# A change to a kernel

A Trainium2 kernel in raw Bass. Each change is traced through the code before it is run; then its result is given, and at the end why.

## The inputs

From the reference program:

~~~python
D_MODEL = 1024
BATCH = 1
SEQ = 256
DEPTH = 1
D_MIX = D_MODEL
D_ATTN = D_MIX // 2
HEAD_DIM_ATTN = 64
N_HEADS_ATTN = D_ATTN // HEAD_DIM_ATTN
D_MLSTM = D_MIX - D_ATTN
HEAD_DIM_MLSTM = 128
N_HEADS_MLSTM = D_MLSTM // HEAD_DIM_MLSTM
IN_SPLITS = (D_ATTN, 2 * D_ATTN, 3 * D_ATTN, 3 * D_ATTN + D_MLSTM, 3 * D_ATTN + 2 * D_MLSTM,
             3 * D_ATTN + 3 * D_MLSTM, 3 * D_ATTN + 3 * D_MLSTM + N_HEADS_MLSTM)
D_IN = 3 * D_ATTN + 3 * D_MLSTM + 2 * N_HEADS_MLSTM
DILATED_BRANCHES = ((128, 1), (512, 4), (2048, 16))
MAX_WINDOW = 2048
Q_BLOCK = 128
CONV_K = 4
MLSTM_CHUNK = 64
N_EXPERTS = 32
TOP_K = 4
D_FF = D_MODEL
SWIGLU_LIMIT = 7.0
SWIGLU_ALPHA = 1.702
EXPERT_BLOCK = 128
EPS = 1e-6
kernel_name = 'hybrid_dilated_attn_mlstm_moe'
_drawn_inputs = setup_inputs
def setup_inputs(seed: int = 0) -> dict:
    key = jax.random.key(seed)
    ks = jax.random.split(key, 20)
    def nrm(k, shape, scale):
        return scale * jax.random.normal(k, shape, jnp.float32)
    L = DEPTH
    return {
        'x': nrm(ks[0], (BATCH, SEQ, D_MODEL), 1.0),
        'norm1_g': 1.0 + nrm(ks[1], (L, D_MODEL), 0.1),
        'w_in': nrm(ks[2], (L, D_MODEL, D_IN), D_MODEL ** -0.5),
        'q_norm_g': 1.0 + nrm(ks[3], (L, HEAD_DIM_ATTN), 0.1),
        'k_norm_g': 1.0 + nrm(ks[4], (L, HEAD_DIM_ATTN), 0.1),
        'conv_w': nrm(ks[5], (L, CONV_K, D_MLSTM), CONV_K ** -0.5),
        'conv_b': nrm(ks[6], (L, D_MLSTM), 0.02),
        'w_mq': nrm(ks[7], (L, N_HEADS_MLSTM, HEAD_DIM_MLSTM, HEAD_DIM_MLSTM), HEAD_DIM_MLSTM ** -0.5),
        'w_mk': nrm(ks[8], (L, N_HEADS_MLSTM, HEAD_DIM_MLSTM, HEAD_DIM_MLSTM), HEAD_DIM_MLSTM ** -0.5),
        'b_igate': nrm(ks[9], (L, N_HEADS_MLSTM), 0.1),
        'b_fgate': jnp.linspace(3.0, 6.0, N_HEADS_MLSTM)[None, :] + nrm(ks[10], (L, N_HEADS_MLSTM), 0.1),
        'mh_norm_g': 1.0 + nrm(ks[11], (L, N_HEADS_MLSTM, HEAD_DIM_MLSTM), 0.1),
        'w_out': nrm(ks[12], (L, D_MIX, D_MODEL), D_MIX ** -0.5),
        'norm2_g': 1.0 + nrm(ks[13], (L, D_MODEL), 0.1),
        'w_router': nrm(ks[14], (L, D_MODEL, N_EXPERTS), D_MODEL ** -0.5),
        'b_router': nrm(ks[15], (L, N_EXPERTS), 0.01),
        'w_gate_up': nrm(ks[16], (L, N_EXPERTS, D_MODEL, 2 * D_FF), D_MODEL ** -0.5),
        'b_gate_up': nrm(ks[17], (L, N_EXPERTS, 2 * D_FF), 0.02),
        'w_down': nrm(ks[18], (L, N_EXPERTS, D_FF, D_MODEL), D_FF ** -0.5),
        'b_down': nrm(ks[19], (L, N_EXPERTS, D_MODEL), 0.02),
    }
def setup_inputs(seed=0):
    import zlib
    import numpy as np
    out = dict(_drawn_inputs(seed))
    spreads = {}
    factors = {'b_igate': 64.0, 'b_gate_up': 5.54, 'b_down': 6.461}
    for name, (base, spread) in spreads.items():
        noise = np.random.default_rng([zlib.crc32(name.encode()), seed]).standard_normal(out[name].shape)
        drawn = base * np.exp(spread * noise) if base else spread * noise
        out[name] = __import__('jax').numpy.asarray(drawn.astype(out[name].dtype))
    for name, factor in factors.items():
        out[name] = (out[name] * factor).astype(out[name].dtype)
    return out
~~~

## The kernel

This version passes the check below. Parts that the changes do not touch are left out, as marked.

~~~python
from contextlib import ExitStack
import numpy as np
import concourse.bass as bass
from concourse import mybir
F32 = mybir.dt.float32
BF16 = mybir.dt.bfloat16
I32 = mybir.dt.int32
U32 = mybir.dt.uint32
ALU = mybir.AluOpType
ACT = mybir.ActivationFunctionType
AX = mybir.AxisListType
P = 128
SEQ = 256
D = 1024
T = SEQ // P
KD = D // P
HALF = D // 2
BANK = 512
HA, DA = 8, 64
HM, DM = 4, 128
TAPS = 4
NE, TOPK = 32, 4
FF = D
CAP = 64
ACC = (2, 3, 4, 5)
TURN = (0, 1, 6, 7)
RUN = 2
DRUN = 4
GUN = KD // RUN
# ... lines 30 to 32 left out
PIECE = RUN * 2 * FF
# ... lines 34 to 37 left out
TINT = (1, 0)
ROUNDS = SEQ // CAP
LIMIT, ALPHA = 7.0, 1.702
EPS = 1e-6
MASKED = -1e30
# ... lines 43 to 49 stand in the diff
    dist = np.concatenate([p - np.arange(P)[None], p + P - np.arange(SEQ)[None]], 1)
    count = np.zeros(dist.shape)
    for window, dil in ((128, 1), (512, 4), (2048, 16)):
        count += (dist >= 0) & (dist <= window) & (dist % dil == 0)
# ... lines 54 to 56 left out
def tint(n):
    return TINT[(n - 1) % LAP]
# ... lines 59 to 69 left out
def layer_kernel(nc, x, norm1_g, w_in, q_norm_g, k_norm_g, conv_w, conv_b, w_mq, w_mk, b_igate, b_fgate,
                 mh_norm_g, w_out, norm2_g, w_router, b_router, w_gate_up, b_gate_up, w_down, b_down,
                 attn_bias, out):
    with ExitStack() as ctx:
        def sb(name, shape, dt=F32):
            return ctx.enter_context(nc.sbuf_tensor(name, shape, dt))
        def sem(name):
            return ctx.enter_context(nc.semaphore(name))
# ... lines 78 to 84 left out
        half = 4 * PIECE
        place = [half]
        def in_second_half(words):
            at = place[0]
# ... lines 89 to 106 left out
        xres = sb("xres", [P, T, D])
# ... lines 108 to 115 left out
        sq_x = attn_tmp[:, 0:D]
        ht = ring[:, 11 * PIECE:11 * PIECE + KD * SEQ].rearrange("p (k n) -> p k n", k=KD)
        mix_flat = ring[:, 11 * PIECE + KD * SEQ:12 * PIECE]
        mix_t = mix_flat.rearrange("p (k n) -> p k n", k=KD)
# ... lines 120 to 126 stand in the diff
        xe_t = xe_flat[:, :].rearrange("p (k n) -> p k n", k=KD)
        last_t = xe_flat[:, :]
# ... lines 129 to 135 stand in the diff
        gate_buf = sb("gate_c", [P, BANK])
        gate_c = gate_buf[:, :]
        wif = gate_buf[:, 0:KD * 2 * HM].rearrange("p (k n) -> p k n", k=KD)
        vec_r = gate_buf[0:ROWS, KD * 2 * HM:KD * 2 * HM + P]
# ... lines 140 to 145 stand in the diff
        squares = sig_buf[:, :]
        up_buf = sb("up_c", [P, BANK])
        up_c = up_buf[:, :]
        wr = up_buf[:, 0:KD * NE].rearrange("p (k n) -> p k n", k=KD)
        br = up_buf[:, KD * NE:KD * NE + NE]
        eps = sb("eps", [P, 1])
        qkg = sb("qkg", [P, 2])
        ident = sb("ident", [P, P])
        ones = sb("ones", [P, P])
        before = s_sb[:, 0, 0:P]
        slot = sb("slot", [P, 2 * CAP])
        expert_no = sb("expert_no", [P, NE])
# ... lines 158 to 163 stand in the diff
        ssqk, rsqk = (small[:, i * 2 * T * HA:(i + 1) * 2 * T * HA].rearrange("p (s t h) -> p s t h", s=2, t=T) for i in range(2))
        mx, nmx, den, rden = (small[:, 64 + i * HA * T:64 + (i + 1) * HA * T].rearrange("p (h t) -> p h t", h=HA) for i in range(4))
        acol = small[:, 128:128 + 2 * T * HM].rearrange("p (s t h) -> p s t h", s=2, t=T)
        em, dm, rm, ssm, rsm = (small[:, 144 + i * T * HM:144 + (i + 1) * T * HM].rearrange("p (t h) -> p t h", t=T) for i in range(5))
        ss2h = sb("ss2h", [P, T, 2])
        ss2 = sb("ss2", [P, T])
        rs2 = sb("rs2", [P, T])
        lg, mask = (sig_buf[:, i * T * NE:(i + 1) * T * NE].rearrange("p (t e) -> p t e", t=T) for i in range(2))
        top_v = sig_buf[:, 2 * T * NE:2 * T * NE + T * 8].rearrange("p (t e) -> p t e", t=T)
        top_i = sb("top_i", [P, T, 8], U32)
        nv0 = sb("nv0", [P, T])
        gate4 = sb("gate4", [P, T, TOPK])
        gsum = sb("gsum", [P, T])
        gate = sb("gate", [P, T, NE])
        pos = sb("pos", [P, T, NE])
        pmax = sb("pmax", [P, 1])
        pm1 = sb("pm1", [1, 1])
        flag = sb("flag", [1, 1], I32)
        bank = [ctx.enter_context(nc.psum_tensor(f"bank{i}", [P, BANK], F32)) for i in range(8)]
# ... lines 183 to 193 left out
        ld_bdn = sem("ld_bdn")
        ld_piece = [sem(f"ld_piece{s}") for s in range(PIECES)]
        ld_last = sem("ld_last")
        ld_g2 = sem("ld_g2")
        ld_brow = [sem(f"ld_brow{i}") for i in range(len(TINT))]
        pool_step = sem("pool_step")
        consts = sem("consts")
# ... lines 201 to 267 left out
        x1_rs = sem("x1_rs")
        ss2_sum = sem("ss2_sum")
        wr_ready = sem("wr_ready")
# ... lines 271 to 276 stand in the diff
        eq_ready = sem("eq_ready")
        top_ready = sem("top_ready")
        top_exp = sem("top_exp")
        mask_ready = sem("mask_ready")
        gates_ready = sem("gates_ready")
        ranks = sem("ranks")
        gate_turned = sem("gate_turned")
        bank6_read = sem("bank6_read")
        pmax_ready = sem("pmax_ready")
        pmax_turned = sem("pmax_turned")
# ... lines 287 to 292 stand in the diff
        xr_turned = sem("xr_turned")
        xe_ready = sem("xe_ready")
        gu_used = sem("gu_used")
        brow_used = sem("brow_used")
# ... lines 297 to 318 left out
        def _(sp):
# ... lines 320 to 322 left out
            def load_brow(e, u):
                sp.dma_start(brow[0:97:32, u, :], b_gate_up[0, e, :].rearrange("(i n) -> i n", n=BANK)).then_inc(ld_brow[u], 16)
# ... lines 325 to 333 left out
            for t in range(T):
                sp.dma_start(xres[:, t, :], x[0, t * P:(t + 1) * P, :]).then_inc(ld_x[t], 16)
# ... lines 336 to 353 left out
            sp.dma_start(wr[:, :, :], w_router[0].rearrange("(k p) n -> p k n", p=P)).then_inc(ld_wr, 16)
            sp.dma_start(br[:, :], b_router[0:1, :].broadcast_to([P, NE])).then_inc(ld_wr, 16)
            sp.dma_start(g2_run[:, :].rearrange("p (q j) -> p q j", j=RUN),
                         norm2_g[0].rearrange("(q p j) -> p q j", p=P, j=RUN)).then_inc(ld_g2, 16)
# ... lines 358 to 368 left out
            load_brow(0, tint(0))
            load_brow(1, tint(1))
            sp.wait_ge(m_num, HM)
            load_gu(1, 0, 6)
            load_gu(1, 1, 7)
            sp.wait_ge(half_mixed, 1)
            load_gu(1, 2, 8)
# ... lines 376 to 385 stand in the diff
                m, was = LOAD_ORDER[at]
                if was >= GUN:
                    return d_used, DN * base + DN * m + was - GUN + 1
                return gu_used, GUN * base + GUN * m + was + 1
            def next_gu(base, far, n):
                sp.wait_ge(brow_used, base + far + n - 1)
                load_brow(far + n, tint(n))
                for h in range(GUN):
                    used, count = free_of(base, n, h)
                    sp.wait_ge(used, count + (GUN if used is gu_used else DN) * far)
                    load_gu(far + n, h, piece_of(n, h))
            def next_d(base, far, n):
                for c in range(DN):
                    used, count = free_of(base, n, GUN + c)
                    sp.wait_ge(used, count + (GUN if used is gu_used else DN) * far)
# ... lines 401 to 426 left out
            for t in range(T):
                for c in range(2):
                    sp.wait_ge(x_final, 2 * t + c + 1)
                    sp.dma_start(out[0, t * P:(t + 1) * P, c * BANK:(c + 1) * BANK],
                                 xres[:, t, c * BANK:(c + 1) * BANK]).then_inc(stored, 16)
            sp.wait_ge(stored, 16 * 2 * T)
        @block.gpsimd
        def _(pool):
            pool.memset(ident[:, :], 0.0).then_inc(pool_step, 1)
            pool.memset(ones[:, :], 1.0).then_inc(pool_step, 1)
# ... lines 437 to 440 left out
            pool.affine_select(out=ident[:, :], in_=ident[:, :], compare_op=ALU.not_equal, fill=1.0, base=0,
                               pattern=[[-1, P]], channel_multiplier=1).then_inc(consts, 1)
# ... lines 443 to 445 left out
            pool.affine_select(out=before, in_=before, compare_op=ALU.not_equal, fill=TAKEN, base=0,
                               pattern=[[-1, P]], channel_multiplier=1).then_inc(consts, 1)
            pool.tensor_copy(expert_no[:, :], expert_i).then_inc(pool_step, 1)
            pool.tensor_copy(slot[:, :], slot_i).then_inc(consts, 1)
            pool.memset(xm[:, :, 0:TAPS - 1], 0.0).then_inc(consts, 1)
            pool.memset(vm[:, :, :, DM:DM + 1], 1.0).then_inc(consts, 1)
            pool.memset(ones_r, 1.0).then_inc(consts, 1)
# ... lines 453 to 455 left out
            pool.affine_select(out=sel, in_=sel, compare_op=ALU.not_equal, fill=1.0, base=0,
                               pattern=[[-1, HM], [0, P]], channel_multiplier=1).then_inc(consts, 1)
# ... lines 458 to 463 left out
        def _(act_e):
# ... lines 465 to 467 left out
            for t in range(T):
# ... lines 469 to 471 left out
                act.activation(sq_x, xres[:, t, :], ACT.Square, accum_out=ss1[:, t:t + 1]).then_inc(x_ms, 1)
# ... lines 473 to 491 left out
            for i in range(2):
                act.wait_ge(z_xm, i + 1)
                if i == 0:
                    act.wait_ge(consts, 6)
                act.activation(xm[:, 2 * i:2 * i + 2, TAPS - 1:PADW], bank[6 + i][:, :].rearrange("p (h n) -> p h n", h=2),
                               ACT.Copy).then_inc(xm_read, 1)
# ... lines 498 to 505 left out
            for n in range(4):
                act.wait_ge(qk_turned, n + 1)
                s, i = n // 2, n % 2
                act.activation(qk_t[:, s, 2 * i:2 * i + 2, :], bank[2 + n][:, :].rearrange("p (j n) -> p j n", j=2),
                               ACT.Copy, scale=qkg[:, s:s + 1]).then_inc(qk_ready, 1)
            for t in range(T):
                act.wait_ge(z_v, t + 1)
                act.activation(v_a[:, t, :], bank[t][:, :], ACT.Copy).then_inc(v_read, 1)
            def turned_p(h):
# ... lines 515 to 517 left out
                act.activation(pt_a[:, h % 2, :], bank[4 + h % 2][:, 0:SW], ACT.Copy).then_inc(pt_ready, 1)
            def mixed_a(j):
# ... lines 520 to 522 left out
                act.activation(mix_t[:, j, :], bank[2 + j % 2][:, (j // 2) * SEQ:(j // 2 + 1) * SEQ], ACT.Copy).then_inc(mix_a, 1)
            for h in range(HA + 2):
                if h < HA:
                    act.wait_ge(s_max, h + 1)
                    for t in range(T):
                        lo, hi = (0, P) if t == 0 else (P, SW)
# ... lines 529 to 534 left out
                if h >= 2 and h % 2 == 0 and h <= 8:
                    n = h // 2 - 1
                    act.wait_ge(z_fill, n + 1)
                    if n < 2:
                        act.activation(vm[:, n, :, 0:DM], bank[n][:, :].rearrange("p (h n) -> p h n", h=HM),
                                       ACT.Copy).then_inc(fill_read, 1)
                    else:
                        act.activation(om[:, n - 2, :], bank[n - 2][:, :], ACT.Copy).then_inc(fill_read, 1)
# ... lines 543 to 549 left out
                if h in (3, 4):
                    dst = (qm_t, km_t)[h - 3]
                    for i in range(2):
                        act.wait_ge(qkm, 2 * (h - 3) + i + 1)
                        act.activation(dst[:, 2 * i:2 * i + 2, :], bank[6 + i][:, :].rearrange("p (h n) -> p h n", h=2),
                                       ACT.Copy).then_inc(qkm_read, 1)
            for h in range(HM):
                act.wait_ge(den_read, T * HM)
                for t in range(T):
                    src = bank[6 * t + h // 2][:, (h % 2) * SEQ:(h % 2) * SEQ + DM]
                    if h + t:
                        act.wait_ge(m_ss, 2 * h + t)
                    act.activation(squares[:, 0:DM], src, ACT.Square, accum_out=ssm[:, t, h:h + 1]).then_inc(m_ss, 1)
# ... lines 563 to 573 left out
            def square_x(t, c):
# ... lines 575 to 579 left out
                act.activation(squares, xres[:, t, c * BANK:(c + 1) * BANK], ACT.Square,
                               accum_out=ss2h[:, t, c:c + 1]).then_inc(x1_ss, 1)
            def rms_x(t):
                act.wait_ge(ss2_sum, t + 1)
                act.activation(rs2[:, t:t + 1], ss2[:, t:t + 1], ACT.Ln, scale=1.0 / D, bias=eps[:, 0:1]).then_inc(act_step, 1)
                act.wait_ge(act_step, 7 + t)
                act.activation(rs2[:, t:t + 1], rs2[:, t:t + 1], ACT.Exp, scale=-0.5).then_inc(x1_rs, 1)
            square_x(0, 0)
            square_x(0, 1)
            rms_x(0)
            for i in range(2):
# ... lines 591 to 599 stand in the diff
                               accum_out=gsum[:, t:t + 1]).then_inc(top_exp, 1)
# ... lines 601 to 609 stand in the diff
            def sigmoid(n):
                act.wait_ge(gate_cut, n + 1)
                act.activation(sig_g, gate_c, ACT.Sigmoid, scale=ALPHA).then_inc(sig_ready, 1)
            def turned(n, dst, src):
                act.wait_ge(act_turned, n + 1)
                act.activation(dst, src[:, :], ACT.Copy).then_inc(act_t_ready, 1)
            def down(n, src=bank[6]):
                act.wait_ge(d_used, DN * n + DN)
                act.wait_ge(y_spread, n + 1)
                act.activation(y_sb, src[:, :], ACT.Copy).then_inc(bank6_read, 1)
            def expert(n, u):
                slots(n, u, bank[6])
                sigmoid(n)
                gathered_rows(n + 1, y_sb)
# ... lines 624 to 644 left out
            with act.If(more > 0):
                with act.Fori(1, ROUNDS) as r:
                    gathered_rows(r * NE, up_c)
                    experts(r * NE)
        @block.vector
        def _(dve):
            steps = [0]
            def step(ins):
                steps[0] += 1
                ins.then_inc(dve_step, 1)
# ... lines 655 to 660 stand in the diff
            dve.wait_ge(g1_turned, 1)
            dve.tensor_copy(vec[:, R_G1:R_G1 + KD], bank[0][:, 0:KD]).then_inc(g1_ready, 1)
            dve.wait_ge(g1_ready, 1)
            for t in range(T):
                for i in range(2):
                    dve.wait_ge(x_turned, 2 * t + i + 1)
                    dve.tensor_tensor(ht[:, 4 * i:4 * i + 4, t * P:(t + 1) * P],
                                      bank[4 + 2 * t + i][:, :].rearrange("p (k n) -> p k n", k=4),
                                      vec[:, R_G1 + 4 * i:R_G1 + 4 * i + 4].unsqueeze(2).broadcast_to([P, 4, P]),
                                      ALU.mult).then_inc(h_ready, 1)
            for s in range(2):
                for t in range(T):
                    dve.wait_ge(qk_sq, 2 * s + t + 1)
                    dve.tensor_reduce(ssqk[:, s, t, :], sq[:, t, :].rearrange("p (h n) -> p h n", h=HA), AX.X,
                                      ALU.add).then_inc(qk_ms, 1)
                if s == 0:
                    continue
                for s2 in range(2):
                    dve.wait_ge(qk_rs, s2 + 1)
                    for t in range(T):
                        dve.tensor_tensor(qk_n[:, s2, t, :].rearrange("p (h n) -> p h n", h=HA),
                                          bank[2 * s2 + t][:, :].rearrange("p (h n) -> p h n", h=HA),
                                          rsqk[:, s2, t, :].unsqueeze(2).broadcast_to([P, HA, DA]),
                                          ALU.mult).then_inc(qk_norm, 1)
# ... lines 685 to 693 left out
            dve.wait_ge(consts, 6)
# ... lines 695 to 697 left out
            dve.scalar_tensor_tensor(out=rows_l, in0=rows_f, scalar=-1.0, in1=rows_f, op0=ALU.mult, op1=ALU.min).then_inc(f_neg, 1)
            dve.wait_ge(xm_read, 2)
            for j in range(TAPS):
                for h in range(HM):
# ... lines 702 to 705 left out
                    else:
                        ins = dve.scalar_tensor_tensor(out=conv[:, h, :], in0=xm[:, h, j:j + SEQ], scalar=tap,
# ... lines 708 to 710 left out
                        else:
                            ins.then_inc(conv_ready, 1)
# ... lines 713 to 725 left out
            def softmax(h):
# ... lines 727 to 731 left out
                for t in range(T):
                    lo, hi = (0, P) if t == 0 else (P, SW)
# ... lines 734 to 737 left out
                dve.tensor_scalar(nmx[:, h, :], mx[:, h, :], -1.0, None, ALU.mult).then_inc(s_max, 1)
            def normalise(h):
# ... lines 740 to 742 left out
                for t in range(T):
                    lo, hi = (0, P) if t == 0 else (P, SW)
                    dve.tensor_scalar(p_a[:, h % 2, lo:hi], p_a[:, h % 2, lo:hi], rden[:, h, t:t + 1], None,
                                      ALU.mult).then_inc(p_ready, 1)
# ... lines 747 to 753 left out
            def weighed(h):
                dve.wait_ge(m_scores, h + 1)
                dve.wait_ge(m_sel, h + 1)
                dve.scalar_tensor_tensor(out=e_m[:, h, :], in0=bank[6 + h % 2][:, 0:SW], scalar=float(DM) ** -0.5,
                                         in1=e_m[:, h, :], op0=ALU.mult, op1=ALU.mult).then_inc(m_g, 1)
            for h in range(HA + 1):
                if h < HA:
                    softmax(h)
                if h == 0:
# ... lines 763 to 766 left out
                    dve.tensor_tensor(xc, conv, sig_c, ALU.mult).then_inc(xc_ready, 1)
# ... lines 768 to 775 left out
            for h in range(HM):
                dve.wait_ge(m_num, HM)
                for t in range(T):
                    at = (h % 2) * SEQ + DM
                    dve.tensor_copy(dm[:, t, h:h + 1], bank[6 * t + h // 2][:, at:at + 1]).then_inc(den_read, 1)
# ... lines 781 to 791 left out
            dve.tensor_tensor(ssm[:, :, :], ssm[:, :, :], dm[:, :, :], ALU.mult).then_inc(m_ms, 1)
# ... lines 793 to 796 left out
            for h in range(HM):
                for t in range(T):
                    o = om[:, t, h * DM:(h + 1) * DM]
                    dve.scalar_tensor_tensor(out=o, in0=bank[6 * t + h // 2][:, (h % 2) * SEQ:(h % 2) * SEQ + DM],
                                             scalar=rm[:, t, h:h + 1], in1=o, op0=ALU.mult, op1=ALU.mult).then_inc(m_out, 1)
            def add_x(t, c):
                dve.wait_ge(mixed, 2 * t + c + 1)
                xs = xres[:, t, c * BANK:(c + 1) * BANK]
                dve.tensor_tensor(xs, bank[ACC[2 * t + c]][:, :], xs, ALU.add).then_inc(x1_ready, 1)
            def sum_x(t):
                dve.wait_ge(x1_ss, 2 * t + 2)
                dve.tensor_tensor(ss2[:, t:t + 1], ss2h[:, t, 0:1], ss2h[:, t, 1:2], ALU.add).then_inc(ss2_sum, 1)
            def turned_1(i):
                dve.wait_ge(h2_turned, 3 + i)
                dve.tensor_copy(ht[:, 4 * i:4 * i + 4, P:SEQ], bank[6 + i][:, :].rearrange("p (k n) -> p k n", k=4))\
                    .then_inc(turned_x1, 1)
            dve.wait_ge(ld_wr, 32)
            dve.tensor_tensor(wr[:, :, :], wr[:, :, :], vec[:, R_G2:R_G2 + KD].unsqueeze(2).broadcast_to([P, KD, NE]),
                              ALU.mult).then_inc(wr_ready, 1)
# ... lines 816 to 821 left out
            sum_x(1)
            turned_1(1)
            dve.engine_nop().then_inc(gu_read, 1)
# ... lines 825 to 831 stand in the diff
                dve.wait_ge(top_max, t + 1)
                dve.max_index(top_i[:, t, :], top_v[:, t, :], lg[:, t, :]).then_inc(top_found, 1)
                dve.wait_ge(top_found, t + 1)
                dve.tensor_tensor(eq[:, t], expert_no[:, :].unsqueeze(1).broadcast_to([P, TOPK, NE]),
                                  top_i[:, t, 0:TOPK].unsqueeze(2).broadcast_to([P, TOPK, NE]), ALU.is_equal).then_inc(eq_ready, 1)
# ... lines 837 to 865 stand in the diff
                    take(e + 1)
                for t in range(T):
                    ins = dve.tensor_scalar(pickg[:, t, :], slot[:, :], pos[:, t, bass.ds(e, 1)],
                                            gate[:, t, bass.ds(e, 1)], ALU.is_equal, ALU.mult)
                ins.then_inc(pickg_ready, 1)
                dve.wait_ge(gu_used, GUN * n + GUN)
                dve.tensor_scalar(gate_c, bank[0][:, :], LIMIT, None, ALU.min).then_inc(gate_cut, 1)
                dve.tensor_scalar(up_c, bank[1][:, :], LIMIT, -LIMIT, ALU.min, ALU.max).then_inc(gu_read, 1)
                dve.wait_ge(gate_cut, n + 1)
                dve.wait_ge(gu_read, n + 2)
                dve.scalar_tensor_tensor(out=up_c, in0=up_c, scalar=1.0, in1=gate_c, op0=ALU.add, op1=ALU.mult).then_inc(act_half, 1)
                dve.wait_ge(act_half, n + 1)
                dve.wait_ge(sig_ready, n + 1)
                dve.tensor_tensor(up_c, up_c, sig_g, ALU.mult).then_inc(act_ready, 1)
                if not last:
                    dve.wait_ge(xr_turned, n + 2)
# ... lines 882 to 895 stand in the diff
                settle()
                dve.tensor_scalar(flag[:, :], pm1[:, :], TAKEN + CAP, None, ALU.is_ge).then_inc(flag_ready, 1)
            experts(0, any_left)
            more = overflow(dve)
            with dve.If(more > 0):
                with dve.Fori(1, ROUNDS) as r:
                    base = r * NE
                    dve.wait_ge(pickg_ready, base)
                    dve.wait_ge(picked, base)
                    dve.tensor_scalar(pos[:, :, :], pos[:, :, :], -float(CAP), None, ALU.add).then_inc(moved, 1)
                    dve.wait_ge(moved, r)
                    take(0)
                    experts(base)
            for t in range(T):
                for c in range(2):
                    dve.wait_ge(acc_final, 2 * t + c + 1)
                    xs = xres[:, t, c * BANK:(c + 1) * BANK]
                    dve.tensor_tensor(xs, bank[ACC[2 * t + c]][:, :], xs, ALU.add).then_inc(x_final, 1)
        @block.tensor
        def _(pe):
# ... lines 916 to 918 left out
            pe.wait_ge(consts, 1)
            keep_warm(WARM[0])
            for t in range(T):
# ... lines 922 to 927 left out
                if t == 0:
                    pe.wait_ge(ld_g1, 16)
                    pe.transpose(bank[0][:, 0:KD], vec_r[R_G1:R_G1 + KD, :], ident[0:KD, 0:KD]).then_inc(g1_turned, 1)
# ... lines 931 to 956 left out
            pe.transpose(bank[5][:, 0:ROWS], vec_r, ident[0:ROWS, 0:ROWS]).then_inc(vec_turned, 1)
# ... lines 958 to 966 left out
            for s in range(2):
                for t in range(T):
                    at = s * SEQ + t * P
# ... lines 970 to 987 left out
            def score(h):
# ... lines 989 to 993 left out
                for t in range(T):
                    lo, hi = (0, P) if t == 0 else (P, SW)
# ... lines 996 to 1003 left out
            def attend(j):
# ... lines 1005 to 1011 left out
                for r in range(2):
                    at = (2 * j + r) * DA
                    pe.matmul(dst[r * DA:(r + 1) * DA, :], v_a[:, 0, at:at + DA], pt_a[:, r, 0:SEQ], start=True, stop=False,
                              skip_group_check=True)
                for r in range(2):
                    at = (2 * j + r) * DA
                    pe.matmul(dst[r * DA:(r + 1) * DA, P:SEQ], v_a[:, 1, at:at + DA], pt_a[:, r, SEQ:SW],
                              start=False, stop=True, skip_group_check=True).then_inc(o_ready, 1)
# ... lines 1020 to 1039 left out
            def m_sum(h):
# ... lines 1041 to 1043 left out
                at = (h % 2) * SEQ
# ... lines 1045 to 1049 left out
            for h in range(HA + 2):
                if h < HA:
# ... lines 1052 to 1054 left out
                    if h == 0:
                        pe.wait_ge(rows_ready, 1)
                        for s, rows in ((0, rows_i), (1, rows_l)):
                            for t in range(T):
                                at = (s * T + t) * HM
# ... lines 1060 to 1063 left out
                if h == 0:
                    pe.wait_ge(consts, 7)
# ... lines 1066 to 1106 left out
            for h in range(HM):
                for t in range(T):
                    mm = pe.transpose(bank[TURN[h]][:, t * P:(t + 1) * P], om[:, t, h * DM:(h + 1) * DM], ident[:, :])
                mm.then_inc(m_turned, 1)
            def turn_x(t, i):
                pe.wait_ge(x1_ready, 2 * t + i + 1)
                for k in range(4):
# ... lines 1114 to 1129 stand in the diff
            out_half(0, 1, range(4, KD)).then_inc(mixed, 1)
            turn_x(0, 0)
            out_half(1, 0, range(4, KD)).then_inc(mixed, 1)
            turn_x(0, 1)
# ... lines 1134 to 1153 stand in the diff
                u = tint(n)
                u_lap = TINT.count(u)
                pe.wait_ge(gu_read, base + LAP * lap + n + 1)
                pe.wait_ge(ld_brow[u], 16 * (TINT_LOADS[u] * round_no + u_lap * lap + tints_before(n)) + 16)
                for i in range(4):
                    h, c = i // 2, i % 2
# ... lines 1160 to 1188 stand in the diff
                pe.wait_ge(bank6_read, n + 2)
                for c in range(2):
                    if done and c:
                        mm.then_inc(done, 1)
                    mm = pe.matmul(bank[ACC[2 * t + c]][:, :], s_sb[c * CAP:(c + 1) * CAP, u, t * P:(t + 1) * P],
                                   y_sb[c * CAP:(c + 1) * CAP, :], start=False, stop=False, skip_group_check=True)
                if done:
# ... lines 1196 to 1207 stand in the diff
                        pe.wait_ge(ld_piece[s], 16 * (PIECE_LOADS[s] * round_no + LOADS_A_LAP * lap + loads_before(n, k // RUN)) + 16)
                    for h in range(2):
                        for c in range(2):
                            at = h * FF + c * BANK
                            mm = pe.matmul(bank[h][c * CAP:(c + 1) * CAP, :], xe_t[:, k, :], w[:, k % RUN, at:at + BANK],
                                           start=False, stop=(k == KD - 1), skip_group_check=True)
                    if k % RUN == RUN - 1:
                        mm.then_inc(gu_used, 1)
            def turn_slots(now, dst):
                pe.wait_ge(pickg_ready, now + 1)
                for t in range(T):
                    mm = pe.transpose(dst[:, t * P:(t + 1) * P], pickg[:, t, :], ident[:, :])
                mm.then_inc(slots_turned, 1)
            def turn_act(now, dst):
                pe.wait_ge(act_ready, now + 1)
                pe.wait_ge(slots_ready, now + 1)
# ... lines 1224 to 1227 left out
            def down(now, lap, n, round_no, turned, dst=bank[6], ks=range(KD)):
                pe.wait_ge(act_t_ready, now + 1)
                for k in ks:
                    s = piece_of(n, GUN + k // DRUN)
                    w = down_piece(s)
                    if k % DRUN == 0:
                        pe.wait_ge(ld_piece[s], 16 * (PIECE_LOADS[s] * round_no + LOADS_A_LAP * lap + loads_before(n, GUN + k // DRUN)) + 16)
                    if n == NE - 1 and k == KD - DRUN // 2:
                        pe.wait_ge(ld_last, 16 * round_no + 16)
                    at = (k % DRUN) * P + (k // DRUN) * CAP
                    for c in range(2):
                        mm = pe.matmul(dst[c * CAP:(c + 1) * CAP, :], turned[:, at:at + CAP], w[:, k % DRUN, c * BANK:(c + 1) * BANK],
                                       start=(k == 0), stop=(k == KD - 1), skip_group_check=True)
                    if k % DRUN == DRUN - 1:
# ... lines 1242 to 1248 stand in the diff
                    if meanwhile:
                        meanwhile(t)
                    else:
                        spread(now - 1, tint(n - 1 if n else NE - 1), t)
                gather(now + 1)
                turn_act(now, bank[6])
                turn_rows(now + 1, y_sb)
                down(now, lap, n, round_no, act_t)
            def last_two(base, round_no):
                n = NE - 2
                now = base + n
                gate_up(base, 0, n, round_no)
                pe.wait_ge(bank6_read, now + 1)
# ... lines 1262 to 1268 left out
                turn_slots(now + 1, bank[7])
                down(now, 0, n, round_no, act_t, ks=range(DRUN))
                turn_act(now + 1, bank[7])
                down(now, 0, n, round_no, act_t, ks=range(DRUN, KD))
                down(now + 1, 0, n + 1, round_no, last_t, bank[0], range(DRUN))
                for t in range(T):
                    spread(now, tint(n), t)
                down(now + 1, 0, n + 1, round_no, last_t, bank[0], range(DRUN, KD))
            def experts(base, round_no, meanwhile=None):
                expert(base, 0, 0, round_no, meanwhile)
                with pe.Fori(0, LAPS) as lap:
                    for n in range(1, 1 + LAP):
                        expert(base, lap, n, round_no)
# ... lines 1282 to 1296 stand in the diff
                with pe.Fori(1, ROUNDS) as r:
                    pe.wait_ge(bank6_read, r * NE + 1)
                    tinted(r * NE, 0, 0, r)
                    gather(r * NE)
                    turn_rows(r * NE, up_c)
                    experts(r * NE, r)
                pe.wait_ge(bank6_read, ROUNDS * NE + 1)
            for t in range(T):
                spread(NE - 1, tint(NE - 1), t, acc_final)
_INS = ['x', 'norm1_g', 'w_in', 'q_norm_g', 'k_norm_g', 'conv_w', 'conv_b', 'w_mq', 'w_mk', 'b_igate', 'b_fgate',
        'mh_norm_g', 'w_out', 'norm2_g', 'w_router', 'b_router', 'w_gate_up', 'b_gate_up', 'w_down', 'b_down']
# ... lines 1308 to 1320 left out
~~~

## The check

Each version is built for the chip and then run in the instruction-level simulator with its race detector on. The run must end, and the outputs must be finite and agree with the reference within bounds. A version can fail by a data race, a semaphore race, a deadlock, NaN or inf, wrong values, a read of memory that it has not written, or a refusal by the build. The simulator fills memory that was never written with NaN and refuses most reads of bytes that still belong to an earlier tile.

## Change 1, to the kernel above

~~~diff
--- before.py
+++ after.py
@@ -43,7 +43,7 @@
 TAKEN = 1000.0
 SW = P + SEQ
 WINS = 4
-WARM = (12, 2, 1, 1)
+WARM = (12, 2)
 R_G1, R_G2, R_MH, R_CB, R_CW, R_QG, R_KG, ROWS = 0, 8, 16, 20, 24, 40, 41, 42
 def attention_bias():
     p = np.arange(P)[:, None]
@@ -120,7 +120,7 @@
         rows_i, rows_f, rows_l, rows_b, ones_r = (mix_flat[0:HM, i * SEQ:(i + 1) * SEQ] for i in range(5))
         late = sb("late", [P, 2 * BANK])
         om = late[:, :].rearrange("p (t n) -> p t n", t=T)
-        bdn = late[0:NE, :]
+        bdn = late[:, 0:BANK]
         act_t = late[:, 0:BANK]
         y_sb = late[:, BANK:2 * BANK]
         xe_flat = sb("xe_t", [P, BANK])
@@ -129,7 +129,7 @@
         slot_i = xe_flat[:, 0:2 * CAP].bitcast(I32)
         expert_i = xe_flat[:, 2 * CAP:2 * CAP + NE].bitcast(I32)
         s_sb = sb("s_sb", [P, len(TINT), SEQ])
-        gate_t = s_sb[0:NE, 1, :]
+        gate_t = s_sb[:, 1, 0:P]
         brow = sb("brow", [P, len(TINT), BANK])
         pickg = sb("pickg", [P, T, 2 * CAP])
         pick = sb("pick", [P, T, CAP])
@@ -140,6 +140,7 @@
         if_c = gate_buf[:, P + KD * 2 * HM:P + (KD + T) * 2 * HM].rearrange("p (t s h) -> p t s h", t=T, s=2)
         eq, eqg = (gate_buf[:, i * T * TOPK * NE:(i + 1) * T * TOPK * NE].rearrange("p (t j e) -> p t j e", t=T, j=TOPK)
                    for i in range(2))
+        part_t = gate_buf[:, T * TOPK * NE:T * TOPK * NE + T * P].rearrange("p (t n) -> p t n", t=T)
         sig_buf = sb("sig_g", [P, BANK])
         sig_g = sig_buf[:, :]
         rows_a = sig_buf[0:HM, 0:SEQ]
@@ -158,6 +159,7 @@
         vec = sb("vec", [P, ROWS])
         bif = sb("bif", [HM, 2])
         g2_run = sb("g2_run", [P, KD])
+        fold = sb("fold", [P, NE])
         ss1 = sb("ss1", [P, T])
         rs1 = sb("rs1", [P, T])
         small = pickg[:, :, :].rearrange("p t n -> p (t n)")
@@ -271,6 +273,8 @@
         turned_x0 = sem("turned_x0")
         turned_x1 = sem("turned_x1")
         h2_turned = sem("h2_turned")
+        logit_parts = sem("logit_parts")
+        part_read = sem("part_read")
         logits = sem("logits")
         top_max = sem("top_max")
         top_found = sem("top_found")
@@ -287,6 +291,10 @@
         flag_ready = sem("flag_ready")
         pos_ready = sem("pos_ready")
         picked = sem("picked")
+        picked_t0 = sem("picked_t0")
+        xr_other = sem("xr_other")
+        xe_early = sem("xe_early")
+        fold_ready = sem("fold_ready")
         pickg_ready = sem("pickg_ready")
         gathered = sem("gathered")
         xr_ready = sem("xr_ready")
@@ -376,10 +384,11 @@
             sp.wait_ge(m_num, HM)
             load_gu(1, 3, 9)
             sp.wait_ge(mix_m, HM)
-            sp.dma_start(bdn, b_down[0]).then_inc(ld_bdn, 16)
+            for g in range(2 * T):
+                sp.dma_start(bdn[g * NE:(g + 1) * NE, :], b_down[0, :, (g % 2) * BANK:(g % 2 + 1) * BANK]).then_inc(ld_bdn, 16)
             sp.wait_ge(mixed, 4)
             load_d(1, 0, 10)
-            sp.wait_ge(logits, T)
+            sp.wait_ge(logit_parts, T)
             load_d(1, 1, 11)
             def free_of(base, n, k):
                 at = TURN_OF[n, k] - PIECES
@@ -591,9 +600,14 @@
                 act.wait_ge(h2_turned, i + 1)
                 act.activation(ht[:, 4 * i:4 * i + 4, 0:P], bank[i][:, :].rearrange("p (k n) -> p k n", k=4),
                                ACT.Copy).then_inc(turned_x0, 1)
+            def part_copy(t):
+                act.wait_ge(logit_parts, t + 1)
+                act.activation(part_t[:, t, :], bank[ACC[t]][:, 0:P], ACT.Copy).then_inc(part_read, 1)
             square_x(1, 0)
+            part_copy(0)
             square_x(1, 1)
             rms_x(1)
+            part_copy(1)
             for t in range(T):
                 act.wait_ge(top_ready, 1)
                 act.activation(gate4[:, t, :], top_v[:, t, 0:TOPK], ACT.Exp, bias=nv0[:, t:t + 1],
@@ -601,9 +615,10 @@
             def gathered_rows(n, dst):
                 act.wait_ge(gathered, n + 1)
                 act.activation(dst, bank[7][:, :], ACT.Copy).then_inc(xr_ready, 1)
-            gathered_rows(0, up_c)
+            act.wait_ge(gathered, 1)
+            act.activation(up_c[:, 0:SEQ], bank[7][:, 0:SEQ], ACT.Copy).then_inc(xr_ready, 1)
             act.wait_ge(gate_turned, 1)
-            act.activation(gate_t, bank[6][0:NE, 0:SEQ], ACT.Copy).then_inc(bank6_read, 1)
+            act.activation(gate_t, bank[6][:, 0:P], ACT.Copy).then_inc(bank6_read, 1)
             def slots(n, u, src):
                 act.wait_ge(slots_turned, n + 1)
                 act.activation(s_sb[:, u, :], src[:, 0:SEQ], ACT.Copy).then_inc(slots_ready, 1)
@@ -655,6 +670,8 @@
             def settle():
                 dve.wait_ge(dve_step, steps[0])
             dve.memset(eps[:, :], EPS).then_inc(eps_ready, 1)
+            dve.wait_ge(consts, 1)
+            dve.tensor_reduce(fold[:, :], ident[:, :].rearrange("p (g e) -> p e g", e=NE), AX.X, ALU.add).then_inc(fold_ready, 1)
             for t in range(T):
                 dve.wait_ge(x_rs, t + 1)
                 dve.tensor_scalar(hn[:, t, :], xres[:, t, :], rs1[:, t:t + 1], None, ALU.mult).then_inc(x_norm, 1)
@@ -825,7 +842,7 @@
             for t in range(T):
                 dve.wait_ge(logits, t + 1)
                 dve.wait_ge(x1_rs, t + 1)
-                step(dve.scalar_tensor_tensor(out=lg[:, t, :], in0=bank[ACC[t]][:, 0:NE], scalar=rs2[:, t:t + 1],
+                step(dve.scalar_tensor_tensor(out=lg[:, t, :], in0=bank[ACC[t]][:, SEQ:SEQ + NE], scalar=rs2[:, t:t + 1],
                                               in1=br, op0=ALU.mult, op1=ALU.add))
                 settle()
                 dve.max(top_v[:, t, :], lg[:, t, :]).then_inc(top_max, 1)
@@ -837,29 +854,33 @@
                 dve.wait_ge(eq_ready, t + 1)
                 dve.tensor_reduce(mask[:, t, :], eq[:, t].rearrange("p j e -> p e j"), AX.X, ALU.add).then_inc(mask_ready, 1)
             dve.tensor_scalar(nv0[:, :], top_v[:, :, 0], -1.0, None, ALU.mult).then_inc(top_ready, 1)
-            dve.wait_ge(ranks, 1)
-            dve.tensor_copy(pos[:, :, :], bank[ACC[2]][:, 0:T * NE].rearrange("p (t n) -> p t n", t=T)).then_inc(pos_ready, 1)
-            dve.wait_ge(pos_ready, 1)
+            def take_half(e, t):
+                return dve.tensor_scalar(pick[:, t, :], slot[:, 0:CAP], pos[:, t, bass.ds(e, 1)], rs2[:, t:t + 1],
+                                         ALU.is_equal, ALU.mult)
             def take(e):
                 for t in range(T):
-                    ins = dve.tensor_scalar(pick[:, t, :], slot[:, 0:CAP], pos[:, t, bass.ds(e, 1)], rs2[:, t:t + 1],
-                                            ALU.is_equal, ALU.mult)
+                    ins = take_half(e, t)
                 ins.then_inc(picked, 1)
-            take(0)
+            for t in range(T):
+                dve.wait_ge(ranks, t + 1)
+                dve.tensor_copy(pos[:, t, :], bank[ACC[2]][:, t * NE:(t + 1) * NE]).then_inc(pos_ready, 1)
+                dve.wait_ge(pos_ready, t + 1)
+                take_half(0, t).then_inc((picked_t0, picked)[t], 1)
             dve.wait_ge(top_exp, T)
             step(dve.reciprocal(gsum[:, :], gsum[:, :]))
             settle()
             step(dve.tensor_tensor(gate4[:, :, :], gate4[:, :, :], gsum[:, :].unsqueeze(2).broadcast_to([P, T, TOPK]), ALU.mult))
             settle()
             step(dve.tensor_tensor(eqg, eq, gate4[:, :, :].unsqueeze(3).broadcast_to([P, T, TOPK, NE]), ALU.mult))
+            dve.wait_ge(gathered, 1)
+            dve.tensor_copy(up_c[:, SEQ:2 * SEQ], bank[7][:, SEQ:2 * SEQ]).then_inc(xr_other, 1)
             settle()
             dve.tensor_reduce(gate[:, :, :], eqg.rearrange("p t j e -> p t e j"), AX.X, ALU.add).then_inc(gates_ready, 1)
-            dve.tensor_reduce(pmax[:, :], pos[:, :, :], AX.XY, ALU.max).then_inc(pmax_ready, 1)
-            def gained():
-                return dve.tensor_tensor(xe_t.rearrange("p (c b) n -> p c b n", c=2),
-                                         bank[7][:, :].rearrange("p (b c n) -> p c b n", b=4, c=2),
-                                         g2_run[:, :].rearrange("p (c b) -> p c b", c=2).unsqueeze(3).broadcast_to([P, 2, 4, CAP]),
-                                         ALU.mult)
+            def gained(lo=0, hi=2 * RUN):
+                return dve.tensor_tensor(xe_t.rearrange("p (c b) n -> p c b n", c=2)[:, :, lo:hi, :],
+                                         bank[7][:, :].rearrange("p (b c n) -> p c b n", b=4, c=2)[:, :, lo:hi, :],
+                                         g2_run[:, :].rearrange("p (c b) -> p c b", c=2)[:, :, lo:hi].unsqueeze(3)
+                                         .broadcast_to([P, 2, hi - lo, CAP]), ALU.mult)
             def expert(e, n, last=False):
                 dve.wait_ge(gathered, n + 1)
                 if not last:
@@ -882,14 +903,18 @@
                     gained().then_inc(xe_ready, 1)
             def experts(base, flagged=None):
                 dve.wait_ge(xr_turned, base + 1)
-                dve.wait_ge(ld_g2, 16)
-                gained().then_inc(xe_ready, 1)
                 if flagged:
+                    dve.wait_ge(ld_g2, 16)
+                    gained(0, RUN).then_inc(xe_early, 1)
+                    gained(RUN, 2 * RUN).then_inc(xe_ready, 1)
                     flagged()
+                else:
+                    gained().then_inc(xe_ready, 1)
                 with dve.Fori(0, NE - 1) as e:
                     expert(e, base + e)
                 expert(NE - 1, base + NE - 1, last=True)
             def any_left():
+                dve.tensor_reduce(pmax[:, :], pos[:, :, :], AX.XY, ALU.max).then_inc(pmax_ready, 1)
                 dve.wait_ge(gates_ready, 1)
                 dve.wait_ge(pmax_turned, 1)
                 step(dve.tensor_reduce(pm1[:, :], bank[ACC[3]][0:1, 0:P], AX.X, ALU.max))
@@ -1114,16 +1139,31 @@
                     c = 4 * i + k
                     mm = pe.transpose(bank[6 * t + i][:, k * P:(k + 1) * P], xres[:, t, c * P:(c + 1) * P], ident[:, :])
                 mm.then_inc(h2_turned, 1)
-            def route(t, half):
-                if t and not half:
+            def logit_part(t, half):
+                if t == 0 and half == 0:
                     pe.wait_ge(wr_ready, 1)
                     pe.wait_ge(x1_ready, 2)
                 pe.wait_ge((turned_x0, turned_x1)[t], half + 1)
-                for k in range(4 * half, 4 * half + 4):
-                    mm = pe.matmul(bank[ACC[t]][:, 0:NE], ht[:, k, t * P:(t + 1) * P], wr[:, k, :],
-                                   start=(k == 0), stop=(k == KD - 1))
+                for g in range(4):
+                    k = 4 * half + g
+                    mm = pe.matmul(bank[ACC[t]][g * NE:(g + 1) * NE, 0:P], wr[:, k, :], ht[:, k, t * P:(t + 1) * P],
+                                   start=(half == 0), stop=(half == 1), skip_group_check=True)
                 if half:
-                    mm.then_inc(logits, 1)
+                    mm.then_inc(logit_parts, 1)
+            def fold_parts(t):
+                pe.wait_ge(part_read, t + 1)
+                if t == 0:
+                    pe.wait_ge(fold_ready, 1)
+                pe.matmul(bank[ACC[t]][:, SEQ:SEQ + NE], part_t[:, t, :], fold[:, :], start=True, stop=True).then_inc(logits, 1)
+            def tint_first(h):
+                if h == 0:
+                    pe.wait_ge(ld_brow[tint(0)], 16)
+                for c in range(2):
+                    i = 2 * h + c
+                    mm = pe.matmul(bank[h][c * CAP:(c + 1) * CAP, :], ones[32 * i:32 * i + 1, 0:CAP],
+                                   brow[32 * i:32 * i + 1, tint(0), :], start=True, stop=False, skip_group_check=True)
+                if h:
+                    mm.then_inc(brow_used, 1)
             pe.wait_ge(mix_m, HM)
             pe.wait_ge(ld_wout[1], 16)
             out_half(0, 0, range(4, KD)).then_inc(mixed, 1)
@@ -1134,20 +1174,20 @@
             out_half(1, 1, range(4, 6))
             turn_x(1, 0)
             out_half(1, 1, range(6, KD)).then_inc(mixed, 1)
-            route(1, 0)
+            logit_part(0, 0)
+            logit_part(0, 1)
+            logit_part(1, 0)
             turn_x(1, 1)
-            route(0, 0)
-            route(0, 1)
-            route(1, 1)
-            def keep_dense(n):
-                for _ in range(n):
-                    pe.matmul(bank[1][:, :], ones[:, :], xres[:, 0, 0:BANK], start=True, stop=True)
+            fold_parts(0)
+            tint_first(0)
+            logit_part(1, 1)
+            tint_first(1)
+            fold_parts(1)
             rank = bank[ACC[2]]
-            keep_dense(WARM[2])
             pe.wait_ge(mask_ready, 1)
-            pe.matmul(rank[:, 0:NE], before, mask[:, 0, :], start=True, stop=True)
+            pe.matmul(rank[:, 0:NE], before, mask[:, 0, :], start=True, stop=True).then_inc(ranks, 1)
             pe.matmul(rank[:, NE:2 * NE], ones[:, :], mask[:, 0, :], start=True, stop=False)
-            keep_dense(WARM[3])
+            pe.matmul(bank[ACC[3]][:, 0:SEQ], ones[:, :], xres[:, 0, 0:SEQ], start=True, stop=True)
             pe.wait_ge(mask_ready, 2)
             pe.matmul(rank[:, NE:2 * NE], before, mask[:, 1, :], start=False, stop=True).then_inc(ranks, 1)
             def tinted(base, lap, n, round_no):
@@ -1160,29 +1200,33 @@
                     mm = pe.matmul(bank[h][c * CAP:(c + 1) * CAP, :], ones[32 * i:32 * i + 1, 0:CAP],
                                    brow[32 * i:32 * i + 1, u, :], start=True, stop=False, skip_group_check=True)
                 mm.then_inc(brow_used, 1)
-            def gather(n):
-                pe.wait_ge(picked, n + 1)
-                for t in range(T):
+            def gather(n, first=False):
+                pe.wait_ge(picked_t0 if first else picked, n + 1)
+                for t in range(T):
+                    if first and t:
+                        pe.wait_ge(picked, n + 1)
                     for c in range(2):
                         mm = pe.matmul(bank[7][c * CAP:(c + 1) * CAP, :], pick[:, t, :], xres[:, t, c * BANK:(c + 1) * BANK],
                                        start=(t == 0), stop=(t == T - 1), skip_group_check=True)
                 mm.then_inc(gathered, 1)
-            def turn_rows(n, src):
+            def turn_rows(n, src, first=False):
                 pe.wait_ge(xr_ready, n + 1)
                 runs = src.rearrange("p (q m j) -> p q j m", q=2, j=RUN)
                 for b in range(2 * RUN):
+                    if first and b == RUN:
+                        pe.wait_ge(xr_other, 1)
                     mm = pe.transpose(bank[7][:, b * P:(b + 1) * P], runs[:, b // RUN, b % RUN, :], ident[:, :])
                 mm.then_inc(xr_turned, 1)
             def start_sum(t):
                 if t == 0:
-                    pe.wait_ge(ld_bdn, 16)
+                    pe.wait_ge(ld_bdn, 16 * 2 * T)
                     pe.wait_ge(bank6_read, 1)
                     pe.wait_ge(x1_ready, 4)
                     pe.wait_ge(top_max, T)
                     pe.wait_ge(flag_ready, 1)
-                for c in range(2):
-                    mm = pe.matmul(bank[ACC[2 * t + c]][:, :], gate_t[:, t * P:(t + 1) * P], bdn[:, c * BANK:(c + 1) * BANK],
-                                   start=True, stop=False, skip_group_check=True)
+                for g in (2 * t, 2 * t + 1):
+                    mm = pe.matmul(bank[ACC[g]][:, :], gate_t[g * NE:(g + 1) * NE, :],
+                                   bdn[g * NE:(g + 1) * NE, :], start=True, stop=False, skip_group_check=True)
                 if t == T - 1:
                     mm.then_inc(y_spread, 1)
             def spread(n, u, t, done=None):
@@ -1196,12 +1240,26 @@
                     mm.then_inc(done, 1)
                 elif t == T - 1:
                     mm.then_inc(y_spread, 1)
-            def gate_up(base, lap, n, round_no):
+            def turn_gates():
+                pe.wait_ge(gates_ready, 1)
+                for g in range(2 * T):
+                    mm = pe.matmul(bank[6][g * NE:(g + 1) * NE, 0:P], gate[:, g // 2, :], ident[:, :], start=True, stop=True,
+                                   skip_group_check=True)
+                mm.then_inc(gate_turned, 1)
+                pe.wait_ge(pmax_ready, 1)
+                pe.transpose(bank[ACC[3]][0:1, 0:P], pmax[:, :], ident[:, :]).then_inc(pmax_turned, 1)
+            def gate_up(base, lap, n, round_no, first=False):
                 now = base + LAP * lap + n
                 if n:
                     tinted(base, lap, n, round_no)
-                pe.wait_ge(xe_ready, now + 1)
+                if first:
+                    pe.wait_ge(xe_early, 1)
+                else:
+                    pe.wait_ge(xe_ready, now + 1)
                 for k in range(KD):
+                    if first and k == RUN:
+                        pe.wait_ge(xe_ready, 1)
+                        turn_gates()
                     s = piece_of(n, k // RUN)
                     w = gu_half(s)
                     if k % RUN == 0:
@@ -1242,7 +1300,7 @@
                         mm.then_inc(d_used, 1)
             def expert(base, lap, n, round_no, meanwhile=None):
                 now = base + LAP * lap + n
-                gate_up(base, lap, n, round_no)
+                gate_up(base, lap, n, round_no, meanwhile is not None)
                 pe.wait_ge(bank6_read, now + 1)
                 turn_slots(now, bank[6])
                 for t in range(T):
@@ -1282,15 +1340,8 @@
                 for n in range(NE - LAST, NE - 2):
                     expert(base, 0, n, round_no)
                 last_two(base, round_no)
-            tinted(0, 0, 0, 0)
-            gather(0)
-            turn_rows(0, up_c)
-            pe.wait_ge(gates_ready, 1)
-            for t in range(T):
-                mm = pe.transpose(bank[6][0:NE, t * P:(t + 1) * P], gate[:, t, :], ident[:, :])
-            mm.then_inc(gate_turned, 1)
-            pe.wait_ge(pmax_ready, 1)
-            pe.transpose(bank[ACC[3]][0:1, 0:P], pmax[:, :], ident[:, :]).then_inc(pmax_turned, 1)
+            gather(0, first=True)
+            turn_rows(0, up_c, first=True)
             experts(0, 0, start_sum)
             more = overflow(pe)
             with pe.If(more > 0):
~~~

### Trace

1. Hunks in order.
- `WARM` loses the two `keep_dense` counts.
- `bdn` becomes `late[:, 0:BANK]`; `gate_t` becomes `s_sb[:, 1, 0:P]`.
- New `part_t` (`gate_buf` columns 256:512, the bytes of `eqg`), new `fold` [128, 32], six new semaphores.
- SP: four `bdn` DMAs on `ld_bdn`; `load_d(1, 1, 11)` waits on `logit_parts`.
- ACT: `part_copy(t)` reads `bank[ACC[t]][:, 0:128]`; the first row copy covers `bank[7][:, 0:256]` only; `gate_t` comes from `bank[6][:, 0:128]`.
- DVE: builds `fold`; logits read at columns 256:288; `pos` and `pick` per tile; a new copy of `bank[7][:, 256:512]`; `gained` split; `pmax` moved into `any_left`.
- PE: `route` becomes `logit_part` and `fold_parts`; `tint_first`; `ranks` raised twice; a filler matmul on bank 5; `first` forms of `gather`, `turn_rows`, `gate_up`; `start_sum` by quadrant; `turn_gates`.

2. `fold` and the logits. With `p (g e) -> p e g`, `fold[p, e]` sums `ident[p, 32g+e]`, so it is 1 where p mod 32 = e. `consts` is 1 after the `affine_select` that finishes `ident`, and `fold_parts(0)` waits `fold_ready`. `logit_part` writes quadrant g with k = g (start) and k = 4+g (accumulate). Starts in different quadrants clear different zero regions, so the four sums stay apart. `fold_parts` gives out[n, e] = sum over g of part[32g+e, n], the full logit. Its `start=True` clears bits only, after `part_read`. The 512 bytes of `fold` are small growth.

3. Could `logit_part` overwrite banks 2 and 3 before `add_x` has read them? `add_x(0,0)` reads bank 2 and `add_x(0,1)` bank 3; `pe.wait_ge(x1_ready, 2)` stands before the first `logit_part(0, 0)` and covers both. `wr_ready` is waited there too. `logit_part(1, 0)` needs `turned_x1 >= 1`, from `turn_x(1, 0)`, issued earlier on PE. The order of lines 816 to 821 is left out.

4. `part_t` against `eqg`. Both are columns 256:512. `part_t[:, 1]` is last read by `fold_parts(1)`, which raises `logits` to 2; DVE waits `logits >= 2` before it reaches the `eqg` write. `eq` is columns 0:256, disjoint. Each half of `part_t` is written by `part_copy(t)` before `pe.wait_ge(part_read, t + 1)` passes.

5. `tint_first` on banks 0 and 1. ACT reads these for `turned_x0`; `logit_part(0, 1)` waited `turned_x0 >= 2` earlier. The removed `tinted(0,0,0,0)` waited `gu_read >= 1`, raised after `turned_1(1)`, which reads banks 6 and 7, not 0 and 1. `keep_dense`, which wrote bank 1 with `start=True`, is gone, so the seeded bias survives until `gate_up`. `brow_used` still rises once for expert 0. `WARM[2]` and `WARM[3]` have no printed user left.

6. `load_d(1, 1, 11)` overwrites piece 11, which holds `ht` and `mix_t`. The last reader of `ht` is now `logit_part(1, 1)`, which raises `logit_parts` to 2 = T. The wait matches the reader.

7. Bank 4 (`rank`, `ACC[2]`). PE lines:
- A: `rank[:, 0:NE]`, `.then_inc(ranks, 1)`, so `ranks` = 1.
- B: `rank[:, NE:2 * NE]`, `ones`, start, no wait before it.
- filler on bank 5, then `pe.wait_ge(mask_ready, 2)`.
- C: `rank[:, NE:2 * NE]`, accumulate, `ranks` = 2.
DVE, trip t = 0: `dve.wait_ge(ranks, 1)`, then `tensor_copy(pos[:, 0, :], bank[4][:, 0:32])`. Does anything hold B or C away from this read? B follows A at once. C waits only on `mask_ready >= 2`, which DVE raised before entering this loop. PE waits on no `pos_ready`; its next DVE-side wait is `picked_t0` in `gather`, after C. So a DVE read of bank 4 is unordered with two PE writes to bank 4 over all 128 partitions. The columns differ, but the Trainium skill, page "PSUM — Partial Sum Buffer", states that two engines in one bank and quadrant collide even at disjoint columns. The old code waited for the single increment on C. Finding: a bank conflict with no ordering on any schedule. Trip t = 1 waits `ranks >= 2` and is ordered.

8. Filler on bank 5. `add_x(1,1)` reads it and raises `x1_ready` to 4; `turn_x(1, 1)` waited for 4. The next use is the `pmax` transpose on PE itself.

9. `gather(0, first=True)`. t = 0 waits `picked_t0 >= 1`, t = 1 waits `picked >= 1`; `picked` still counts one for expert 0. Bank 7 was read by `turned_1(1)`, and `logit_part(1, 1)` waited `turned_x1 >= 2`.

10. Bank 7 after the gather. ACT: `wait_ge(gathered, 1)`, reads `bank[7][:, 0:SEQ]`. DVE: `wait_ge(gathered, 1)`, reads `bank[7][:, SEQ:2 * SEQ]`. Neither waits on `xr_ready` or `xr_other`. The same page counts a ScalarE read with a VectorE read of one bank as a collision. Further, `turn_rows(first)` writes b = 0 (columns 0:128) and b = 1 (128:256) after `xr_ready >= 1` alone; `xr_other` is waited only at b = 2. These PE writes are unordered with the DVE read of the same bank. The SBUF side is sound: q = 0 reads `up_c[:, 0:256]`, q = 1 the other half after `xr_other`. Second and third bank conflicts, later than step 7.

11. `gained` split. The view gives k = 4c + b; `gained(0, 2)` writes k = 0, 1, 4, 5. `gate_up(first)` reads k = 0, 1 after `xe_early` and waits `xe_ready >= 1` at k = 2. Later rounds pass `meanwhile=None`, so they use the old wait, and `ld_g2` has long been met.

12. `turn_gates`. out[e, n] = gate[n, g//2, e] in quadrant g; `start_sum` pairs it with `bdn` quadrant g, columns (g % 2)·512, into bank `ACC[g]`: tile g//2, half g % 2, as `add_x` maps them. The four row tiles write four different banks. `ld_bdn` reaches 64 = 16·2·T. Deadlock? `pmax_ready` is raised at the head of `any_left`, after both `gained` calls and before the wait on `pmax_turned`, so PE proceeds. `turn_slots` waits `bank6_read >= 1` before reusing bank 6. `bdn` shares bytes with `act_t`, whose first write follows `turn_act`, issued after `start_sum` on PE, where matmuls complete in program order.

13. Weighing. Shapes, values and semaphore counts close, and no wait cycle appears. Three unordered same-bank pairs remain: first the `pos[:, 0]` read of bank 4 against matmuls B and C, then ACT against DVE on bank 7, then the b = 0, 1 transposes against the DVE read of bank 7. All touch disjoint columns, so a check that tracked bytes alone would let them through; by the bank rule each is a conflict. The forecast is a data race, met first on bank 4.

Verdict before the run: it fails with a data race (chance of passing: 30 in 100).

### Result

The version failed with a data race.

~~~text
PsumBankConflict: PSUM bank conflict (core 0): DVE READ(bank4) and the earlier PE WRITE(bank4) both use PSUM bank 4, partitions 0-31, and nothing orders them: the earlier instruction is PE instruction #352 and engine DVE is only synchronized with PE instructions through #351.
Prior Instruction I-1928 :  PE Matmult out=[dt.float32@bank4_set+32:[[512, 128], [1, 32]]] in=[dt.float32@sig_g_set+64:[[512, 128], [1, 32]], dt.float32@ones_set:[[128, 128], [1, 128]]] start_tensor_calc=True stop_tensor_calc=False tile_size=(128, 128) tile_position=(0, 0) 
Current Instruction I-1282 : DVE TensorCopy wait:S[ranks]>=1 out=[dt.float32@pos_set:[[64, 128], [1, 32]]] in=[dt.float32@bank4_set:[[512, 128], [1, 32]]]  update:S[pos_ready]++1
~~~

## Trying a fix

Step 7 found it: I-1928, PE #352, is line B, writing `bank4_set+32`; I-1282 is the DVE `pos[:, 0]` copy, ordered only through #351, line A. The cure is separate banks for tile 1's ranks and, for step 10's slips, the rows DVE copies.

~~~diff
--- before.py
+++ after.py
@@ -864,5 +864,5 @@
             for t in range(T):
                 dve.wait_ge(ranks, t + 1)
-                dve.tensor_copy(pos[:, t, :], bank[ACC[2]][:, t * NE:(t + 1) * NE]).then_inc(pos_ready, 1)
+                dve.tensor_copy(pos[:, t, :], bank[ACC[2 - 2 * t]][:, t * NE:(t + 1) * NE]).then_inc(pos_ready, 1)
                 dve.wait_ge(pos_ready, t + 1)
                 take_half(0, t).then_inc((picked_t0, picked)[t], 1)
@@ -874,5 +874,5 @@
             step(dve.tensor_tensor(eqg, eq, gate4[:, :, :].unsqueeze(3).broadcast_to([P, T, TOPK, NE]), ALU.mult))
             dve.wait_ge(gathered, 1)
-            dve.tensor_copy(up_c[:, SEQ:2 * SEQ], bank[7][:, SEQ:2 * SEQ]).then_inc(xr_other, 1)
+            dve.tensor_copy(up_c[:, SEQ:2 * SEQ], bank[6][:, SEQ:2 * SEQ]).then_inc(xr_other, 1)
             settle()
             dve.tensor_reduce(gate[:, :, :], eqg.rearrange("p t j e -> p t e j"), AX.X, ALU.add).then_inc(gates_ready, 1)
@@ -1184,11 +1184,11 @@
             tint_first(1)
             fold_parts(1)
-            rank = bank[ACC[2]]
+            rank, rank_1 = bank[ACC[2]], bank[ACC[0]]
             pe.wait_ge(mask_ready, 1)
             pe.matmul(rank[:, 0:NE], before, mask[:, 0, :], start=True, stop=True).then_inc(ranks, 1)
-            pe.matmul(rank[:, NE:2 * NE], ones[:, :], mask[:, 0, :], start=True, stop=False)
+            pe.matmul(rank_1[:, NE:2 * NE], ones[:, :], mask[:, 0, :], start=True, stop=False)
             pe.matmul(bank[ACC[3]][:, 0:SEQ], ones[:, :], xres[:, 0, 0:SEQ], start=True, stop=True)
             pe.wait_ge(mask_ready, 2)
-            pe.matmul(rank[:, NE:2 * NE], before, mask[:, 1, :], start=False, stop=True).then_inc(ranks, 1)
+            pe.matmul(rank_1[:, NE:2 * NE], before, mask[:, 1, :], start=False, stop=True).then_inc(ranks, 1)
             def tinted(base, lap, n, round_no):
                 u = tint(n)
@@ -1202,4 +1202,5 @@
                 mm.then_inc(brow_used, 1)
             def gather(n, first=False):
+                parts = ((bank[7], 0, SEQ), (bank[6], SEQ, BANK)) if first else ((bank[7], 0, BANK),)
                 pe.wait_ge(picked_t0 if first else picked, n + 1)
                 for t in range(T):
@@ -1207,6 +1208,8 @@
                         pe.wait_ge(picked, n + 1)
                     for c in range(2):
-                        mm = pe.matmul(bank[7][c * CAP:(c + 1) * CAP, :], pick[:, t, :], xres[:, t, c * BANK:(c + 1) * BANK],
-                                       start=(t == 0), stop=(t == T - 1), skip_group_check=True)
+                        for dst, lo, hi in parts:
+                            mm = pe.matmul(dst[c * CAP:(c + 1) * CAP, lo:hi], pick[:, t, :],
+                                           xres[:, t, c * BANK + lo:c * BANK + hi],
+                                           start=(t == 0), stop=(t == T - 1), skip_group_check=True)
                 mm.then_inc(gathered, 1)
             def turn_rows(n, src, first=False):
~~~

Matmuls B and C now write bank 2, whose logits DVE read and settled before `mask_ready` reached 1. The first gather's upper columns go to bank 6, free since `turned_x1` reached 1 and reused only after PE waited `xr_other`; ACT and the first transposes keep bank 7. Semaphore counts and SBUF totals stay as they were. The remaining risk is a fault in unrun later code or left-out lines, so a pass is likely. Chance of passing: 83 in 100.

The patched version passed the check.

The pass confirms that the reported bank 4 pair is gone; the check on bank 7 was never seen to fail, so those hunks are not proven alone, and the patched version was not run on a chip. It cures the fault with no added wait, keeping the early start. It gives up width: the first gather issues eight matmuls for four. That bank 6 was free rests partly on left-out lines 816 to 821.

## Why change 1 failed

The deciding rule comes from the Trainium skill, page "PSUM — Partial Sum Buffer": two engines in one bank and quadrant collide even at disjoint columns. In the original kernel the single `ranks` increment sat on the last rank matmul, so the DVE read followed all three writes.

By that page a chip raises `PSUM_COLLISION` and can return wrong `pos` values when the accesses overlap in time; the failing version was not run on a chip.

The trace in hindsight. The trace's forecast was right, and step 7 decided it. Step 2 is false in "The 512 bytes of `fold`": 32 fp32 values make 128 bytes per partition. Step 5 is false in "`turned_1(1)`, which reads banks 6 and 7": it reads `bank[6 + i]` with i = 1, bank 7 alone. Neither affects the finding. The message settles the doubt of step 13: the check goes by bank, not bytes. The conflicts of step 10 were not reached in the failing run, and the patched version no longer contains them. Steps 2, 3 and 5 rested partly on left-out lines: the `consts` count, the `add_x` order and the uses of `WARM`.

To carry over. When a semaphore increment is put on an earlier matmul so that a PSUM reader starts sooner, list every later access by another engine to that bank and quadrant, reads as well as matmul writes, and find the wait that orders each with the read, or move one of the two to another bank; disjoint columns do not protect it.
